# Reordered start-up of the hybrid conv/pool/FFN block: constant loads and their transposes, first w_in units split by halves, PSUM slot plan for the first jobs

A Trainium2 kernel in raw Bass, reviewed for correctness before it was run.

## The reference

~~~python
import jax, jax.numpy as jnp
from jax import lax
import numpy as np
D_MODEL = 1024
BATCH = 1
SEQ = 1024
DEPTH = 1
D_MIX = D_MODEL
D_CONV = D_MIX // 2
N_CONV_HEADS = 8
CONV_WIDTH = 31
D_POOL = D_MIX - D_CONV
POOL_WINDOWS = (2, 4, 8, 16)
N_POOL_GROUPS = len(POOL_WINDOWS)
POOL_GROUP_DIM = D_POOL // N_POOL_GROUPS
D_IN = 2 * D_CONV + D_POOL
D_FF = 2816
FFN_CONV_WIDTH = 3
EPS = 1e-6
kernel_name = "hybrid_conformer_pool_convffn_block"
def _rmsnorm(x, g):
    xf = x.astype(jnp.float32)
    y = xf * lax.rsqrt(jnp.mean(xf * xf, axis=-1, keepdims=True) + EPS)
    return (y * g.astype(jnp.float32)).astype(x.dtype)
def _layernorm(x, g, b):
    xf = x.astype(jnp.float32)
    mu = jnp.mean(xf, axis=-1, keepdims=True)
    xc = xf - mu
    var = jnp.mean(xc * xc, axis=-1, keepdims=True)
    y = xc * lax.rsqrt(var + EPS) * g.astype(jnp.float32) + b.astype(jnp.float32)
    return y.astype(x.dtype)
def _causal_dwconv(x, w, b):
    k, c = w.shape
    y = lax.conv_general_dilated(
        x, w[:, None, :].astype(x.dtype), window_strides=(1,),
        padding=((k - 1, 0),), dimension_numbers=("NWC", "WIO", "NWC"),
        feature_group_count=c)
    return y + b
def _conformer_conv_mixer(a_val, a_gate, conv_w, conv_b, ln_g, ln_b):
    h = a_val * jax.nn.sigmoid(a_gate)
    h = _causal_dwconv(h, conv_w, conv_b)
    h = _layernorm(h, ln_g, ln_b)
    return jax.nn.silu(h)
def _multiscale_pool_mixer(xb, pool_w, pool_scale):
    bsz, s, _ = xb.shape
    xg = xb.reshape(bsz, s, N_POOL_GROUPS, POOL_GROUP_DIM).astype(jnp.float32)
    cs = jnp.cumsum(xg, axis=1)
    pos = jnp.arange(1, s + 1, dtype=jnp.float32)
    outs = []
    for gi, w in enumerate(POOL_WINDOWS):
        c = cs[:, :, gi]
        lag = jnp.pad(c[:, : s - w], ((0, 0), (w, 0), (0, 0)))
        cnt = jnp.minimum(pos, float(w))[None, :, None]
        outs.append((c - lag) / cnt - xg[:, :, gi])
    d = jnp.stack(outs, axis=2).astype(xb.dtype)
    y = jnp.einsum("bsgc,gcd->bsgd", d, pool_w).reshape(bsz, s, D_POOL)
    return y * pool_scale
def setup_inputs(seed: int = 0) -> dict:
    key = jax.random.key(seed)
    ks = jax.random.split(key, 17)
    f32 = jnp.float32
    L = DEPTH
    def nrm(k, shape, scale):
        return jax.random.normal(k, shape, f32) * scale
    return {
        "x": jax.random.normal(ks[0], (BATCH, SEQ, D_MODEL), f32),
        "norm_mix_g": 1.0 + nrm(ks[1], (L, D_MODEL), 0.05),
        "w_in": nrm(ks[2], (L, D_MODEL, D_IN), D_MODEL ** -0.5),
        "conv_a_w": nrm(ks[3], (L, CONV_WIDTH, D_CONV), CONV_WIDTH ** -0.5),
        "conv_a_b": nrm(ks[4], (L, D_CONV), 0.02),
        "ln_a_g": 1.0 + nrm(ks[5], (L, D_CONV), 0.05),
        "ln_a_b": nrm(ks[6], (L, D_CONV), 0.02),
        "pool_w": nrm(ks[7], (L, N_POOL_GROUPS, POOL_GROUP_DIM, POOL_GROUP_DIM), POOL_GROUP_DIM ** -0.5),
        "pool_scale": 1.0 + nrm(ks[8], (L, D_POOL), 0.1),
        "w_out": nrm(ks[9], (L, D_MIX, D_MODEL), D_MIX ** -0.5),
        "norm_ffn_g": 1.0 + nrm(ks[10], (L, D_MODEL), 0.05),
        "w_up": nrm(ks[11], (L, D_MODEL, 2 * D_FF), D_MODEL ** -0.5),
        "conv_f_w": nrm(ks[12], (L, FFN_CONV_WIDTH, D_FF), FFN_CONV_WIDTH ** -0.5),
        "conv_f_b": nrm(ks[13], (L, D_FF), 0.02),
        "w_down": nrm(ks[14], (L, D_FF, D_MODEL), D_FF ** -0.5),
        "norm_final_g": 1.0 + nrm(ks[15], (D_MODEL,), 0.05),
    }
def reference(x, norm_mix_g, w_in, conv_a_w, conv_a_b, ln_a_g, ln_a_b, pool_w,
              pool_scale, w_out, norm_ffn_g, w_up, conv_f_w, conv_f_b, w_down,
              norm_final_g):
    for l in range(DEPTH):
        h = _rmsnorm(x, norm_mix_g[l])
        proj = h @ w_in[l]
        a_val, a_gate, b_in = jnp.split(proj, [D_CONV, 2 * D_CONV], axis=-1)
        ya = _conformer_conv_mixer(a_val, a_gate, conv_a_w[l], conv_a_b[l],
                                   ln_a_g[l], ln_a_b[l])
        yb = _multiscale_pool_mixer(b_in, pool_w[l], pool_scale[l])
        x = x + jnp.concatenate([ya, yb], axis=-1) @ w_out[l]
        h = _rmsnorm(x, norm_ffn_g[l])
        gate, val = jnp.split(h @ w_up[l], 2, axis=-1)
        gate = _causal_dwconv(gate, conv_f_w[l], conv_f_b[l])
        x = x + (jax.nn.silu(gate) * val) @ w_down[l]
    return _rmsnorm(x, norm_final_g)
_drawn_inputs = setup_inputs
def setup_inputs(seed=0):
    import zlib
    import numpy as np
    out = dict(_drawn_inputs(seed))
    spreads = {}
    factors = {'conv_a_b': 3.925, 'ln_a_b': 7.258, 'conv_f_b': 6.64}
    for name, (base, spread) in spreads.items():
        noise = np.random.default_rng([zlib.crc32(name.encode()), seed]).standard_normal(out[name].shape)
        drawn = base * np.exp(spread * noise) if base else spread * noise
        out[name] = __import__('jax').numpy.asarray(drawn.astype(out[name].dtype))
    for name, factor in factors.items():
        out[name] = (out[name] * factor).astype(out[name].dtype)
    return out
~~~

## The kernel before

This version passed the check below.

Parts that the change does not touch are left out, as marked.

~~~python
from contextlib import ExitStack
import concourse.bass as bass
from concourse import mybir
P = 128
BANK = 512
F32 = mybir.dt.float32
F32R = mybir.dt.float32r
ALU = mybir.AluOpType
ACT = mybir.ActivationFunctionType
def hybrid_block(nc, x, norm_mix_g, w_in, conv_a_w, conv_a_b, ln_a_g, ln_a_b, pool_w, pool_scale,
                 w_out, norm_ffn_g, w_up, conv_f_w, conv_f_b, w_down, norm_final_g, out):
    _, SEQ, D = x.shape
    DEPTH, TAPS, D_CONV = conv_a_w.shape
    GROUPS, GDIM = pool_w.shape[1:3]
    D_FF = w_down.shape[1]
    FTAPS = conv_f_w.shape[1]
    WINDOWS = (2, 4, 8, 16)
    EPS = 1e-6
    KT = D // P
    TT = SEQ // P
    HALF = SEQ // 2
    HT = TT // 2
    CT = D_CONV // P
    FT = D_FF // P
    CHUNKS = FT // 2
# ... lines 26 to 29 left out
    out_rows = out.rearrange("b (m p) d -> p (b m) d", p=P)
    w_in_v = w_in[0].rearrange("(k p) n -> p k n", p=P)
    w_out_v = w_out[0].rearrange("(k p) n -> p k n", p=P)
    w_up_v = w_up[0].rearrange("(k p) n -> p k n", p=P)
    w_down_v = w_down[0].rearrange("(k p) n -> p k n", p=P)
    pool_w_v = pool_w[0].rearrange("g c d -> c g d")
    counter = [0]
    def jobs(n):
        counter[0] += n
        return list(range(counter[0] - n, counter[0]))
    SLOT, J = {}, {}
    for key, s in (
            [(("t1", 0), 3), (("t1", 1), 2), (("t1", 2), 1), (("const",), 0), (("t1", 3), 3), (("t1", 4), 2),
             (("t1", 5), 0), (("t1", 6), 3), (("t1", 7), 0)] +
            [(("in", n), (n + 1) % 4) for n in range(2 * CT + 3)] +
            [(("ln", 0, 0), 0), (("ln", 0, 1), 1), (("back", 0, 0), 3), (("back", 0, 1), 0), (("in", 2 * CT + 3), 2)] +
            [(("pool", 0), 3), (("pool", 1), 0), (("pool", 2), 3), (("pool", 3), 0)] +
            [(("out", 0), 1), (("out", 1), 2), (("out", 2), 0), (("t2", 0), 3), (("t2", 1), 1),
             (("ln", 1, 0), 3), (("ln", 1, 1), 0), (("out", 3), 2), (("back", 1, 0), 3), (("back", 1, 1), 0),
             (("out", 4), 1), (("t2", 2), 3), (("t2", 3), 0), (("out", 5), 2), (("t2", 4), 1),
             (("out", 6), 3), (("t2", 5), 2), (("out", 7), 0), (("t2", 6), 3), (("t2", 7), 0)]):
        J[key] = jobs(1)[0]
        SLOT[J[key]] = s
    J_CONST = J["const",]
    J_T1, J_OUT, J_T2 = ([J[kind, m] for m in range(TT)] for kind in ("t1", "out", "t2"))
    J_IN = [J["in", n] for n in range(2 * CT + GROUPS)]
    J_POOL = [J["pool", n] for n in range(GROUPS)]
    J_LN, J_BACK = ([[J[kind, h, b] for b in range(2)] for h in range(2)] for kind in ("ln", "back"))
    F_SLOT = 1
    UPS = 4
    J_FFN = jobs(UPS)[0]
    J_BODY = counter[0]
    BODY = UPS + TT
    SLOT |= {J_FFN + n: (F_SLOT + n) % 4 for n in range(UPS)}
    def up_job(i, r):
        return J_FFN + r if isinstance(i, int) and i == 0 else i * BODY + (J_BODY - BODY + r)
    def down_job(i, m):
        if isinstance(i, int) and i == CHUNKS - 1:
            return J_BODY + i * BODY + m
        return i * BODY + (J_BODY + UPS + m)
    IN_COLS = (0, D_CONV, W2, D_CONV + W2, 2 * D_CONV + W2, 2 * D_CONV)
    OUT_ROWS = (0, 2, 6, 4)
    U_OUT = len(IN_COLS)
    U_FFN = U_OUT + len(OUT_ROWS)
    W_SLOT = (0, 1, 2, 0, 1, 2, 0, 1, 2, 3)
    FFN_SLOT = {"g": 0, "v": 1, "d": 2}
    POOL_UNITS = 2
    HI0, LO0 = 2 * U_FFN, 2 * (U_FFN - POOL_UNITS)
    def ffn_half(kind, i, t):
        if kind == "d":
            return 6 * (CHUNKS - 1) + 5 + t if isinstance(i, int) and i == CHUNKS - 1 else i * 6 + (9 + t)
        o = 2 * t + (kind == "v")
        return 1 + o if isinstance(i, int) and i == 0 else i * 6 + (o - 1)
    def raw_loads(q, par):
        return q * 8 + (16 - 8 * par)
    with ExitStack() as ctx:
        def sb(name, shape, dt=F32):
            return ctx.enter_context(nc.sbuf_tensor(name, shape, dt))
        def sem(name):
            return ctx.enter_context(nc.semaphore(name))
        ROWS = TAPS + 4
        BIAS, LN_G, LN_B, SCALE = range(TAPS, ROWS)
# ... lines 92 to 99 left out
        RING = 4
# ... lines 101 to 107 left out
        IN, FFN, FINAL, LN = range(4)
# ... lines 109 to 114 left out
        with nc.sbuf_tensor("pw_hi", [P, GROUPS, P], F32R) as pw_hi:
            with nc.sbuf_tensor("pw_lo", [P, GROUPS, P], F32R) as pw_lo:
                pass
        gain = sb("gain", [P, D])
        with nc.sbuf_tensor("conv", [P, 2, CT, HALF], F32) as conv:
            with nc.sbuf_tensor("tokens", [P, GROUPS, SEQ], F32) as tokens:
                pass
            with nc.sbuf_tensor("w_hi3", [P, 2 * D], F32R) as w_hi3:
                with nc.sbuf_tensor("w_lo3", [P, 2 * D], F32R) as w_lo3:
# ... lines 124 to 132 left out
        slot = [ctx.enter_context(nc.psum_tensor(f"slot{s}", [P, 2 * BANK], F32)) for s in range(4)]
        def slot_of(n):
            return slot[SLOT[n]]
        consts_loaded = sem("consts_loaded")
# ... lines 137 to 181 left out
        PIECES = ([("t1", m) for m in range(TT)] + [("ya", 0, j) for j in range(CT)] +
# ... lines 183 to 185 left out
        DONE = {piece: n + 1 for n, piece in enumerate(PIECES)}
        LIGHT = {(0, 1): 15, (1, 0): 14, (2, 0): 14, (3, 0): 6, (1, 1): 9, (2, 1): 15, (3, 1): 20}
# ... lines 188 to 191 left out
        WINDOW_STEPS = [sum(2 * (k + 1) for k in range(g, GROUPS)) for g in range(GROUPS)]
        LN_STEPS = 2 * HT + 2
# ... lines 194 to 204 left out
        for m in range(TT):
            read[J_OUT[m]] = (x1_done, m + 1)
            read[J_T2[m]] = (act_lo_done, DONE["t2", m])
        def half_of(buf, columns, t):
            if columns:
                return buf.rearrange("p (k n) -> p k n", k=KT)[:, :, t * P:(t + 1) * P]
            return buf[:, t * D:(t + 1) * D]
        def whole(buf, columns):
            return buf.rearrange("p (k n) -> p k n", k=KT if columns else 2)
        block = ctx.enter_context(nc.Block())
        @block.sync
        def _(sp):
            def load_x(m):
                sp.dma_start(x_sb[:, m, :], x_rows[:, m, :]).then_inc(x_loaded[m], 16)
            def load_gain(src):
                sp.dma_start(gain[:, :], src.broadcast_to([P, D])).then_inc(gain_loaded, 16)
            def load_unit(q):
                if q >= 2 + POOL_UNITS:
                    sp.wait_ge(lo_done, 2 * (q - 2 - POOL_UNITS) + 2)
                elif q >= 2:
                    sp.wait_ge(lo_pool_done, 2 * (q - 2) + 2)
                if q < U_OUT:
                    src = w_in_v[:, :, IN_COLS[q]:IN_COLS[q] + W2]
                else:
                    src = w_out_v[:, OUT_ROWS[q - U_OUT]:OUT_ROWS[q - U_OUT] + 2, :]
                sp.dma_start(whole(raw[:, q % 2, :], q < U_OUT), src).then_inc(raw_loaded[q % 2], 16)
            def load_ffn(kind, i, par):
                if kind == "d":
                    src = w_down_v[:, bass.ds(i * 2, 2), :]
                else:
                    src = w_up_v[:, :, bass.ds(i * W2 + (D_FF if kind == "v" else 0), W2)]
                sp.dma_start(whole(raw[:, par, :], kind != "d"), src).then_inc(raw_loaded[par], 16)
            load_x(0)
            load_gain(norm_mix_g)
            for m in range(1, HT):
                load_x(m)
            load_unit(0)
            load_x(HT)
            load_unit(1)
            for m in range(HT + 1, TT):
                load_x(m)
            for q in range(2, U_FFN):
                load_unit(q)
            sp.wait_ge(pe_done, J_POOL[-1] + 1)
            load_gain(norm_ffn_g)
            sp.wait_ge(lo_done, LO0 - 2)
            load_ffn("g", 0, 0)
            sp.wait_ge(lo_done, LO0)
            load_ffn("v", 0, 1)
            for j in range(CT):
                for h in range(2):
                    sp.wait_ge(conv_done[h], j + 1)
                load_x(HT + j)
            sp.wait_ge(lo_done, LO0 + ffn_half("g", 0, 1))
            load_ffn("g", 1, 0)
            sp.wait_ge(lo_done, LO0 + ffn_half("v", 0, 1))
            load_ffn("v", 1, 1)
            def body(i, par, last=False):
                sp.wait_ge(lo_done, ffn_half("g", i, 1) + LO0)
                load_ffn("d", i - 1, par)
                if not last:
                    sp.wait_ge(lo_done, ffn_half("v", i, 1) + LO0)
                    load_ffn("g", i + 1, 1 - par)
                    sp.wait_ge(lo_done, ffn_half("d", i - 1, 1) + LO0)
                    load_ffn("v", i + 1, par)
            with sp.Fori(1, CHUNKS - 2, 2) as i:
# ... lines 271 to 273 left out
            body(CHUNKS - 1, 1, last=True)
            sp.wait_ge(lo_done, LO0 + ffn_half("v", CHUNKS - 1, 1))
            load_ffn("d", CHUNKS - 1, 0)
            sp.wait_ge(normed, 2 * TT)
            load_gain(norm_final_g.rearrange("(a d) -> a d", a=1))
            for m in range(TT):
                sp.wait_ge(out_ready, m + 1)
                sp.dma_start(out_rows[:, m, :], raw[:, m % 4 // 2, (m % 2) * D:(m % 2 + 1) * D])\
                  .then_inc(stored[m % 4], 16)
            for b in range(4):
                sp.wait_ge(stored[b], 16 * TT // 4)
        @block.gpsimd
        def _(pool):
            nc.gpsimd.memset(ident[:, :], 0.0).then_inc(ident_ready, 1)
            pool.wait_ge(ident_ready, 1)
            nc.gpsimd.affine_select(out=ident[:, :], in_=ident[:, :], compare_op=ALU.not_equal, fill=1.0,
                                    base=0, pattern=[[-1, P]], channel_multiplier=1).then_inc(ident_ready, 1)
            nc.gpsimd.memset(eps[:, :], EPS).then_inc(small_ready, 1)
            for t in range(WINDOWS[-1]):
                nc.gpsimd.memset(inv_count[:, t:t + 1], 1.0 / (t + 1)).then_inc(small_ready, 1)
            def unit_lo(q):
                s, columns = W_SLOT[q], q < U_OUT
                for t in range(2):
                    pool.wait_ge(hi_done, 2 * q + t + 1)
                    nc.gpsimd.tensor_tensor(half_of(w_lo[s][:, :], columns, t),
                                            half_of(raw[:, q % 2, :], columns, t),
                                            half_of(w_hi[s][:, :].bitcast(F32), columns, t),
                                            ALU.subtract).then_inc(lo_pool_done, 1)
            def windows(g, before):
                pool.wait_ge(tokens_ready, GROUPS - g)
                if g == GROUPS - 1:
                    pool.wait_ge(u_done, CT)
                else:
                    pool.wait_ge(d_step, 3 * (GROUPS - 1 - g))
                src = tokens[:, g, :]
                for b in range(g + 1):
                    w, dst = 2 ** b, tmp[:, b % 2, :]
                    if b:
                        pool.wait_ge(window_step, before + 2 * b)
                    nc.gpsimd.tensor_tensor(dst[:, w:SEQ], src[:, w:SEQ], src[:, 0:SEQ - w],
                                            ALU.add).then_inc(window_step, 1)
                    nc.gpsimd.tensor_copy(dst[:, 0:w], src[:, 0:w]).then_inc(window_step, 1)
                    src = dst
            def light_taps(j, h, first=1, end=TAPS):
                pool.wait_ge(first_tap_done, light_first[j, h] + 1)
                for s in range(first, min(end, LIGHT[j, h])):
                    n = light_before[j, h] + s - 1
                    pool.wait_ge(product_done, n + 1)
                    if s > 1:
                        pool.wait_ge(light_step, n)
                    dst = conv[:, h, j, (s if h == 0 else 0):HALF]
                    nc.gpsimd.tensor_tensor(dst, dst, prod[:, n % RING, (s if h == 0 else 0):HALF],
                                            ALU.add).then_inc(light_step, 1)
            for q in range(POOL_UNITS):
                unit_lo(q)
            light_taps(0, 1)
            light_taps(1, 0)
            light_taps(2, 0)
            light_taps(3, 0)
            windows(3, 0)
            windows(2, WINDOW_STEPS[3])
            light_taps(1, 1, 1, 5)
            light_taps(1, 1, 5)
            windows(1, WINDOW_STEPS[2])
            windows(0, WINDOW_STEPS[1])
            light_taps(2, 1)
            light_taps(3, 1)
        @block.scalar
        def _(act):
            act.dma_start(raw_rows[0:TAPS, :], conv_a_w[0]).then_inc(consts_loaded, 16)
            for r, v in ((BIAS, conv_a_b), (LN_G, ln_a_g), (LN_B, ln_a_b), (SCALE, pool_scale)):
                act.dma_start(raw_rows[r:r + 1, :], v).then_inc(consts_loaded, 16)
            act.dma_start(raw_frows[0:FTAPS, :], conv_f_w[0]).then_inc(consts_loaded, 16)
            act.dma_start(raw_frows[FTAPS:FTAPS + 1, :], conv_f_b).then_inc(consts_loaded, 16)
            act.dma_start(pw_raw, pool_w_v).then_inc(pool_w_loaded, 16)
            def norm_std(row, m):
                n = row * TT + m + 1
                act.wait_ge(squares_done, n - 1)
                squares = (z_sb if row == IN else tmp)[:, m % 2, :]
                nc.scalar.activation(squares, x_sb[:, m, :], ACT.Square,
                                     accum_out=sumsq[:, row, m:m + 1]).then_inc(squares_done, 1)
                act.wait_ge(squares_done, n)
                nc.scalar.activation(std[:, row, m:m + 1], sumsq[:, row, m:m + 1], ACT.Sqrt,
                                     bias=eps[:, 0:1], scale=1.0 / D).then_inc(std_done, 1)
            def transposed_hi(n, m):
                act.wait_ge(pe_done, n + 1)
                nc.scalar.activation(act_hi[:, :, m * P:(m + 1) * P],
                                     slot_of(n)[:, :].rearrange("p (k n) -> p k n", k=KT),
                                     ACT.Copy).then_inc(act_hi_done, 1)
            def unit_hi(q, last_user=None):
                act.wait_ge(raw_loaded[q % 2], raw_loads(q, q % 2))
                if last_user is not None:
                    act.wait_ge(pe_done, last_user + 1)
                s, columns = W_SLOT[q], q < U_OUT
                for t in range(2):
                    nc.scalar.activation(half_of(w_hi[s][:, :], columns, t),
                                         half_of(raw[:, q % 2, :], columns, t), ACT.Copy).then_inc(hi_done, 1)
            act.wait_ge(small_ready, 1)
            for m in range(TT):
                act.wait_ge(x_loaded[m], 16)
                norm_std(IN, m)
                if m >= 1:
                    transposed_hi(J_T1[m - 1], m - 1)
                if m == 3:
                    act.wait_ge(pe_done, J_CONST + 1)
                    consts = slot_of(J_CONST)
                    nc.scalar.activation(chan[:, :, :], consts[:, 0:CT * ROWS]
                                         .rearrange("p (c r) -> p c r", c=CT), ACT.Copy).then_inc(chan_ready, 1)
                    nc.scalar.activation(fchan[:, :, :], consts[:, BANK:BANK + FT * (FTAPS + 1)]
                                         .rearrange("p (c r) -> p c r", c=FT), ACT.Copy).then_inc(chan_ready, 1)
                if m in (4, 5):
                    unit_hi(m - 4)
            transposed_hi(J_T1[TT - 1], TT - 1)
            act.wait_ge(pool_w_loaded, 16)
            act.wait_ge(normed, TT)
            nc.scalar.activation(pw_hi[:, :, :], pw_raw, ACT.Copy).then_inc(pw_done, 1)
            def gate_sigmoid(j):
                n = J_IN[2 * j + 1]
                act.wait_ge(pe_done, n + 1)
                if j >= 2:
                    act.wait_ge(u_done, j - 1)
                nc.scalar.activation(tmp[:, j % 2, :], slot_of(n)[:, :], ACT.Sigmoid).then_inc(sig_done, 1)
            def pool_tokens(g):
                n = J_IN[2 * CT + GROUPS - 1 - g]
                act.wait_ge(pe_done, n + 1)
                nc.scalar.activation(tokens[:, g, :], slot_of(n)[:, :], ACT.Copy).then_inc(tokens_ready, 1)
            def light_products(j, h, first=0, end=TAPS):
                if first == 0:
                    act.wait_ge(u_done, j + 1)
# ... lines 403 to 405 left out
                for s in range(max(first, 1), min(end, LIGHT[j, h])):
# ... lines 407 to 410 left out
                    nc.scalar.activation(prod[:, n % RING, a - h * HALF:HALF], u[:, j, a - s:(h + 1) * HALF - s],
                                         ACT.Copy, scale=chan[:, j, TAPS - 1 - s:TAPS - s]).then_inc(product_done, 1)
            def ln_z(h):
                a = h * HT
                act.wait_ge(ln_step, LN_STEPS * h + 2 * HT)
                nc.scalar.activation(std[:, LN, a:a + HT], mean_var[:, a:a + HT, 1], ACT.Sqrt,
                                     bias=eps[:, 0:1]).then_inc(ln_std_done, 1)
# ... lines 418 to 423 left out
            def ln_silu(h):
                for j in range(CT):
                    n = J_BACK[h][j // 2]
                    y = slot_of(n)[:, (j % 2) * BANK:(j % 2 + 1) * BANK]
                    act.wait_ge(pe_done, n + 1)
                    nc.scalar.activation(y, y, ACT.Silu, scale=chan[:, j, LN_G:LN_G + 1],
                                         bias=chan[:, j, LN_B:LN_B + 1]).then_inc(silu_done, 1)
                    act.wait_ge(silu_done, h * CT + j + 1)
                    nc.scalar.activation(act_hi[:, j, h * HALF:(h + 1) * HALF], y,
                                         ACT.Copy).then_inc(act_hi_done, 1)
            unit_hi(2)
            gate_sigmoid(0)
# ... lines 436 to 459 left out
            def difference_hi(n):
                g = GROUPS - 1 - n
                act.wait_ge(d_step, 3 * (n + 1))
                nc.scalar.activation(act_hi[:, CT + g, :], tokens[:, g, :], ACT.Copy).then_inc(act_hi_done, 1)
            for n in range(GROUPS - 1):
                difference_hi(n)
            unit_hi(8, J_IN[2 * CT + 3])
            difference_hi(GROUPS - 1)
            def pool_output(n):
                g = GROUPS - 1 - n
                act.wait_ge(pe_done, J_POOL[n] + 1)
                nc.scalar.activation(act_hi[:, CT + g, :], slot_of(J_POOL[n])[:, :], ACT.Copy,
                                     scale=chan[:, g, SCALE:SCALE + 1]).then_inc(act_hi_done, 1)
            pool_output(0)
            pool_output(1)
# ... lines 475 to 482 left out
            def ffn_hi(kind, i, t, q, par, last_user=None):
                act.wait_ge(raw_loaded[par], raw_loads(q, par))
                if last_user is not None:
                    act.wait_ge(pe_done, last_user + 1)
                nc.scalar.activation(half_of(w_hi[FFN_SLOT[kind]][:, :], kind != "d", t),
                                     half_of(raw[:, par, :], kind != "d", t), ACT.Copy).then_inc(hi_done, 1)
            def t2_std(m):
                act.wait_ge(x1_done, m + 1)
                if m >= 2:
                    act.wait_ge(pe_done, J_T2[m - 2] + 1)
                norm_std(FFN, m)
            t2_std(0)
# ... lines 495 to 516 left out
            def body(i, par, first=False, last=False):
# ... lines 518 to 523 left out
                for t in range(2):
                    f = i * 2 + t
                    gate, value = up_job(i, 2 * t), up_job(i, 2 * t + 1)
                    c = fchan[:, f, :] if isinstance(i, int) else fchan[:, bass.ds(f, 1), :].squeeze(1)
                    act.wait_ge(pe_done, gate + 1)
                    if not first:
                        act.wait_ge(gv_lo_done, i * 2 + (t - 1))
# ... lines 531 to 539 left out
                    act.wait_ge(gated, i * 2 + (t + 1))
                    nc.scalar.activation(gv_hi[:, par, t, :], tmp[:, t, :], ACT.Copy).then_inc(gv_hi_done, 1)
            body(0, 0, first=True)
            with act.Fori(1, CHUNKS - 2, 2) as i:
# ... lines 544 to 547 left out
            for t in range(2):
                ffn_hi("d", CHUNKS - 1, t, U_FFN + 3 * CHUNKS - 1, 0, down_job(CHUNKS - 2, TT - 1))
            act.wait_ge(gv_lo_done, FT)
            for m in range(TT):
                act.wait_ge(x2_done, m + 1)
                norm_std(FINAL, m)
        @block.vector
        def _(dve):
# ... lines 556 to 569 left out
            def transposed_lo(n, m, count):
                dve.wait_ge(act_hi_done, count)
                cols = slice(m * P, (m + 1) * P)
                nc.vector.tensor_tensor(act_lo[:, :, cols], slot_of(n)[:, :].rearrange("p (k n) -> p k n", k=KT),
                                        act_hi[:, :, cols].bitcast(F32), ALU.subtract).then_inc(act_lo_done, 1)
            def unit_lo(q):
                s, columns = W_SLOT[q], q < U_OUT
                for t in range(2):
                    dve.wait_ge(hi_done, 2 * q + t + 1)
                    nc.vector.tensor_tensor(half_of(w_lo[s][:, :], columns, t),
                                            half_of(raw[:, q % 2, :], columns, t),
# ... lines 581 to 674 left out
            def yb_lo(n):
                g = GROUPS - 1 - n
                dve.wait_ge(act_hi_done, DONE["yb", n])
                nc.vector.scalar_tensor_tensor(act_lo[:, CT + g, :], slot_of(J_POOL[n])[:, :],
                                               chan[:, g, SCALE:SCALE + 1], act_hi[:, CT + g, :].bitcast(F32),
                                               ALU.mult, ALU.subtract).then_inc(act_lo_done, 1)
            unit_lo(2)
            dve.wait_ge(normed, TT)
            dve.wait_ge(chan_ready, 2)
            make_u(0)
            dve.wait_ge(u_done, 1)
# ... lines 686 to 744 left out
            def ffn_lo(kind, i, t, par):
                s = FFN_SLOT[kind]
                dve.wait_ge(hi_done, ffn_half(kind, i, t) + HI0)
                nc.vector.tensor_tensor(half_of(w_lo[s][:, :], kind != "d", t),
                                        half_of(raw[:, par, :], kind != "d", t),
                                        half_of(w_hi[s][:, :].bitcast(F32), kind != "d", t),
                                        ALU.subtract).then_inc(lo_done, 1)
            for m in range(HT + 1, TT):
                x1(m)
# ... lines 754 to 761 left out
            def gate(i, t):
# ... lines 763 to 766 left out
                for s in (1, 2):
                    if s == 2:
                        dve.wait_ge(gate_one, i * 2 + (t + 1))
                    nc.vector.scalar_tensor_tensor(tmp[:, t, s:SEQ], ps[:, 0:SEQ - s],
                                                   c[:, FTAPS - 1 - s:FTAPS - s], tmp[:, t, s:SEQ],
                                                   ALU.mult, ALU.add).then_inc(gate_one if s == 1 else gate_taps, 1)
            def gate_times_value(i, t):
                dve.wait_ge(gate_silu, i * 2 + (t + 1))
                dve.wait_ge(pe_done, up_job(i, 2 * t + 1) + 1)
                nc.vector.tensor_tensor(tmp[:, t, :], tmp[:, t, :], slot[(F_SLOT + 2 * t + 1) % 4][:, :],
                                        ALU.mult).then_inc(gated, 1)
            def gv_low(i, t, par):
                dve.wait_ge(gv_hi_done, i * 2 + (t + 1))
                nc.vector.tensor_tensor(gv_lo[:, par, t, :], tmp[:, t, :], gv_hi[:, par, t, :].bitcast(F32),
                                        ALU.subtract).then_inc(gv_lo_done, 1)
            def add_down(i, m):
                dve.wait_ge(pe_done, down_job(i, m) + 1)
                if isinstance(i, int) and i == 0:
                    dve.wait_ge(normed, 2 * TT)
# ... lines 786 to 788 left out
                nc.vector.tensor_tensor(x_sb[:, m, :], x_sb[:, m, :], slot[(F_SLOT + m) % 4][:, :],
                                        ALU.add).then_inc(x2_done if last else x_added, 1)
            def body(i, par, down=True, last=False):
                gpar, vpar = (par, 1 - par) if down else (0, 1)
                if down:
# ... lines 794 to 831 left out
        def _(pe):
            last_in = {}
            def slot_read(n):
                if SLOT[n] in last_in:
                    pe.wait_ge(*read[last_in[SLOT[n]]])
                last_in[SLOT[n]] = n
            def three_passes(out_ap, st, mv, first, last):
# ... lines 839 to 844 left out
            def constants():
                pe.wait_ge(consts_loaded, 16 * 7)
                slot_read(J_CONST)
                ps = slot_of(J_CONST)
# ... lines 849 to 851 left out
                R = FTAPS + 1
                for c in range(FT):
                    mm = nc.tensor.transpose(ps[:, BANK + c * R:BANK + (c + 1) * R],
                                             raw_frows[0:R, c * P:(c + 1) * P], ident[0:R, 0:R])
                mm.then_inc(pe_done, 1)
            def transpose_tile(n, m, count):
                slot_read(n)
                pe.wait_ge(normed, count)
                for k in range(KT):
                    mm = nc.tensor.transpose(slot_of(n)[:, k * P:(k + 1) * P], tmp[:, m % 2, k * P:(k + 1) * P],
                                             ident[:, :])
                mm.then_inc(pe_done, 1)
            pe.wait_ge(ident_ready, 2)
            for m in range(HT + 1):
                if m == 3:
                    constants()
                transpose_tile(J_T1[m], m, m + 1)
            def column_part(ps, s, t, h):
                w = [whole(b[s][:, :], True)[:, :, t * P:(t + 1) * P] for b in (w_hi, w_lo)]
                for k in range(KT):
                    mm = three_passes(ps[:, bank[h]], [b[:, k, :] for b in w],
                                      [a[:, k, bank[h]] for a in act], k == 0, k == KT - 1)
                return mm
            def column_tile(ps, s, t):
                column_part(ps, s, t, 0)
                column_part(ps, s, t, 1).then_inc(pe_done, 1)
            order = [(2 * (j // 2) + b, j % 2) for j in range(CT) for b in range(2)] + [(4, 1), (4, 0), (5, 1), (5, 0)]
            def in_projection(n):
                q, t = order[n]
                slot_read(J_IN[n])
                pe.wait_ge(lo_done, 2 * (q - POOL_UNITS) + t + 1)
                column_tile(slot_of(J_IN[n]), W_SLOT[q], t)
            for n in range(2):
                slot_read(J_IN[n])
                pe.wait_ge(lo_pool_done, 2 * n + 1)
                pe.wait_ge(act_lo_done, DONE["t1", HT - 1])
                column_part(slot_of(J_IN[n]), W_SLOT[n], 0, 0)
                for m in ((5, 6), (7,))[n]:
                    transpose_tile(J_T1[m], m, m + 1)
            pe.wait_ge(act_lo_done, DONE["t1", TT - 1])
            for n in range(2):
                column_part(slot_of(J_IN[n]), W_SLOT[n], 0, 1).then_inc(pe_done, 1)
            for n in range(2):
                pe.wait_ge(lo_pool_done, 2 * n + 2)
                slot_read(J_IN[2 + n])
                column_tile(slot_of(J_IN[2 + n]), W_SLOT[n], 1)
            def ln_to_tokens(h):
                pe.wait_ge(conv_done[h], CT)
                for b in range(2):
                    n = J_LN[h][b]
                    slot_read(n)
                    for i in range(2):
                        for j in range(CT):
                            cols = slice((2 * b + i) * P, (2 * b + i + 1) * P)
                            mm = nc.tensor.transpose(slot_of(n)[:, i * BANK + j * P:i * BANK + (j + 1) * P],
                                                     conv[:, h, j, cols], ident[:, :])
                    mm.then_inc(pe_done, 1)
            def ln_back(h):
                pe.wait_ge(z_done, HT * (h + 1))
                for b in range(2):
                    n = J_BACK[h][b]
                    slot_read(n)
                    for jj in range(2):
                        for i in range(HT):
                            at = (i % 2) * BANK + (2 * b + jj) * P
                            mm = nc.tensor.transpose(slot_of(n)[:, jj * BANK + i * P:jj * BANK + (i + 1) * P],
                                                     z_sb[:, i // 2, at:at + P], ident[:, :])
                    mm.then_inc(pe_done, 1)
            def out_units(m, rs, first=False, last=False):
                n = J_OUT[m]
# ... lines 922 to 924 left out
                for r in rs:
                    q, k0 = U_OUT + r, OUT_ROWS[r]
                    made = ("ya", m // HT, CT - 1) if r < 2 else ("yb", 2 * r - 3)
                    pe.wait_ge(act_lo_done, DONE[made])
                    pe.wait_ge(lo_done, 2 * (q - POOL_UNITS) + 2)
                    for kk in range(2):
                        for h in range(2):
# ... lines 932 to 936 left out
                if last:
                    mm.then_inc(pe_done, 1)
            def out_projection(m):
                out_units(m, (0, 1, 2, 3), True, True)
# ... lines 941 to 946 left out
            slot_read(J_IN[-1])
            pe.wait_ge(lo_done, 2 * (q - POOL_UNITS) + t + 1)
            column_part(slot_of(J_IN[-1]), W_SLOT[q], t, 0)
            ln_back(0)
            column_part(slot_of(J_IN[-1]), W_SLOT[q], t, 1).then_inc(pe_done, 1)
            def pool_product(n):
                g = GROUPS - 1 - n
                slot_read(J_POOL[n])
                pe.wait_ge(act_lo_done, DONE["diff", n])
                for h in range(2):
                    mm = three_passes(slot_of(J_POOL[n])[:, bank[h]], (pw_hi[:, g, :], pw_lo[:, g, :]),
                                      [a[:, CT + g, bank[h]] for a in act], True, True)
                mm.then_inc(pe_done, 1)
            out_units(0, (0, 1), first=True)
            pe.wait_ge(pw_done, 2)
            pool_product(0)
            pool_product(1)
# ... lines 964 to 988 left out
            def up(i, t, kind, first=False):
# ... lines 990 to 992 left out
                elif isinstance(i, int) and i == 1:
                    pe.wait_ge(gate_taps if kind == "g" else gated, t + 1)
                else:
                    pe.wait_ge(x_added, i * TT + (r + UPS - 2 * TT + 1))
                pe.wait_ge(lo_done, ffn_half(kind, i, t) + LO0)
                column_tile(slot[(F_SLOT + r) % 4], FFN_SLOT[kind], t)
            def down(i, par):
                last = isinstance(i, int) and i == CHUNKS - 1
                for m in range(TT):
                    if m < UPS:
                        if last:
                            pe.wait_ge(x_added, i * TT + (m - UPS + 1))
                        else:
                            pe.wait_ge(gated if m % 2 else gate_taps, i * 2 + (2 + m // 2 + 1))
                    else:
                        pe.wait_ge(x2_done if last else x_added, (0 if last else i * TT) + (m - UPS + 1))
                    if m == 0:
                        pe.wait_ge(lo_done, ffn_half("d", i, 1) + LO0)
                        pe.wait_ge(gv_lo_done, i * 2 + 2)
                    cols = slice(m * P, (m + 1) * P)
                    for kk in range(2):
                        for h in range(2):
                            mm = three_passes(slot[(F_SLOT + m) % 4][:, bank[h]],
                                              [b[:, par, kk, cols] for b in (gv_hi, gv_lo)],
                                              [whole(b[FFN_SLOT["d"]][:, :], False)[:, kk, bank[h]]
                                               for b in (w_hi, w_lo)], kk == 0, kk == 1)
                    mm.then_inc(pe_done, 1)
            def body(i, par):
                for t in range(2):
                    up(i, t, "g")
                    up(i, t, "v")
                down(i - 1, 1 - par)
            pe.wait_ge(act_lo_done, DONE["t2", HT - 1])
            for r, kind in enumerate("gv"):
                slot_read(J_FFN + r)
                pe.wait_ge(lo_done, LO0 + ffn_half(kind, 0, 0))
                column_part(slot_of(J_FFN + r), FFN_SLOT[kind], 0, 0)
                t2(TT - 2 + r)
            pe.wait_ge(act_lo_done, DONE["t2", TT - 1])
            for r, kind in enumerate("gv"):
                column_part(slot_of(J_FFN + r), FFN_SLOT[kind], 0, 1).then_inc(pe_done, 1)
            up(0, 1, "g", first=True)
            up(0, 1, "v", first=True)
# ... lines 1036 to 1043 left out
_INS = ["x", "norm_mix_g", "w_in", "conv_a_w", "conv_a_b", "ln_a_g", "ln_a_b", "pool_w", "pool_scale",
        "w_out", "norm_ffn_g", "w_up", "conv_f_w", "conv_f_b", "w_down", "norm_final_g"]
def kernel(**inputs):
# ... lines 1047 to 1052 left out
    for name in _INS:
        a = np.ascontiguousarray(inputs[name])
        arrays[f"in_{name}"] = a
        args.append(nc.dram_tensor(f"in_{name}", a.shape, mybir.dt.from_np(a.dtype), kind="ExternalInput").ap())
    out = nc.dram_tensor("out_0", inputs["x"].shape, F32, kind="ExternalOutput").ap()
# ... lines 1058 to 1061 left out
~~~

## The change

The change shortens the start of the kernel. The small constant loads move from the Activation queue to the end of the first loads on the SP queue. Their transposes move behind the eight `t1` tiles, so the tensor engine no longer waits for them early. The first two `w_in` units are split into hi and lo parts half by half, both first halves before both second halves, so the first two projections can start sooner. The PSUM slot table follows the new order, and the `hi_done` and `lo_pool_done` counts of the first two units follow it through `half_count`.

~~~diff
--- before.py
+++ after.py
@@ -38,10 +38,10 @@
         counter[0] += n
         return list(range(counter[0] - n, counter[0]))
     SLOT, J = {}, {}
     for key, s in (
-            [(("t1", 0), 3), (("t1", 1), 2), (("t1", 2), 1), (("const",), 0), (("t1", 3), 3), (("t1", 4), 2),
-             (("t1", 5), 0), (("t1", 6), 3), (("t1", 7), 0)] +
+            [(("t1", 0), 3), (("t1", 1), 2), (("t1", 2), 1), (("t1", 3), 0), (("t1", 4), 2),
+             (("t1", 5), 3), (("t1", 6), 0), (("t1", 7), 3), (("const",), 0)] +
             [(("in", n), (n + 1) % 4) for n in range(2 * CT + 3)] +
             [(("ln", 0, 0), 0), (("ln", 0, 1), 1), (("back", 0, 0), 3), (("back", 0, 1), 0), (("in", 2 * CT + 3), 2)] +
             [(("pool", 0), 3), (("pool", 1), 0), (("pool", 2), 3), (("pool", 3), 0)] +
             [(("out", 0), 1), (("out", 1), 2), (("out", 2), 0), (("t2", 0), 3), (("t2", 1), 1),
@@ -73,8 +73,10 @@
     U_FFN = U_OUT + len(OUT_ROWS)
     W_SLOT = (0, 1, 2, 0, 1, 2, 0, 1, 2, 3)
     FFN_SLOT = {"g": 0, "v": 1, "d": 2}
     POOL_UNITS = 2
+    def half_count(q, t):
+        return 2 * t + q + 1 if q < 2 else 2 * q + t + 1
     HI0, LO0 = 2 * U_FFN, 2 * (U_FFN - POOL_UNITS)
     def ffn_half(kind, i, t):
         if kind == "d":
             return 6 * (CHUNKS - 1) + 5 + t if isinstance(i, int) and i == CHUNKS - 1 else i * 6 + (9 + t)
@@ -221,9 +223,9 @@
             def load_unit(q):
                 if q >= 2 + POOL_UNITS:
                     sp.wait_ge(lo_done, 2 * (q - 2 - POOL_UNITS) + 2)
                 elif q >= 2:
-                    sp.wait_ge(lo_pool_done, 2 * (q - 2) + 2)
+                    sp.wait_ge(lo_pool_done, half_count(q - 2, 1))
                 if q < U_OUT:
                     src = w_in_v[:, :, IN_COLS[q]:IN_COLS[q] + W2]
                 else:
                     src = w_out_v[:, OUT_ROWS[q - U_OUT]:OUT_ROWS[q - U_OUT] + 2, :]
@@ -238,12 +240,17 @@
             load_gain(norm_mix_g)
             for m in range(1, HT):
                 load_x(m)
             load_unit(0)
-            load_x(HT)
             load_unit(1)
-            for m in range(HT + 1, TT):
+            for m in range(HT, TT):
                 load_x(m)
+            sp.dma_start(raw_rows[0:TAPS, :], conv_a_w[0]).then_inc(consts_loaded, 16)
+            for r, v in ((BIAS, conv_a_b), (LN_G, ln_a_g), (LN_B, ln_a_b), (SCALE, pool_scale)):
+                sp.dma_start(raw_rows[r:r + 1, :], v).then_inc(consts_loaded, 16)
+            sp.dma_start(raw_frows[0:FTAPS, :], conv_f_w[0]).then_inc(consts_loaded, 16)
+            sp.dma_start(raw_frows[FTAPS:FTAPS + 1, :], conv_f_b).then_inc(consts_loaded, 16)
+            sp.dma_start(pw_raw, pool_w_v).then_inc(pool_w_loaded, 16)
             for q in range(2, U_FFN):
                 load_unit(q)
             sp.wait_ge(pe_done, J_POOL[-1] + 1)
             load_gain(norm_ffn_g)
@@ -290,16 +297,14 @@
                                     base=0, pattern=[[-1, P]], channel_multiplier=1).then_inc(ident_ready, 1)
             nc.gpsimd.memset(eps[:, :], EPS).then_inc(small_ready, 1)
             for t in range(WINDOWS[-1]):
                 nc.gpsimd.memset(inv_count[:, t:t + 1], 1.0 / (t + 1)).then_inc(small_ready, 1)
-            def unit_lo(q):
-                s, columns = W_SLOT[q], q < U_OUT
-                for t in range(2):
-                    pool.wait_ge(hi_done, 2 * q + t + 1)
-                    nc.gpsimd.tensor_tensor(half_of(w_lo[s][:, :], columns, t),
-                                            half_of(raw[:, q % 2, :], columns, t),
-                                            half_of(w_hi[s][:, :].bitcast(F32), columns, t),
-                                            ALU.subtract).then_inc(lo_pool_done, 1)
+            def half_lo(q, t):
+                s = W_SLOT[q]
+                pool.wait_ge(hi_done, half_count(q, t))
+                nc.gpsimd.tensor_tensor(half_of(w_lo[s][:, :], True, t), half_of(raw[:, q, :], True, t),
+                                        half_of(w_hi[s][:, :].bitcast(F32), True, t),
+                                        ALU.subtract).then_inc(lo_pool_done, 1)
             def windows(g, before):
                 pool.wait_ge(tokens_ready, GROUPS - g)
                 if g == GROUPS - 1:
                     pool.wait_ge(u_done, CT)
@@ -323,10 +328,11 @@
                         pool.wait_ge(light_step, n)
                     dst = conv[:, h, j, (s if h == 0 else 0):HALF]
                     nc.gpsimd.tensor_tensor(dst, dst, prod[:, n % RING, (s if h == 0 else 0):HALF],
                                             ALU.add).then_inc(light_step, 1)
-            for q in range(POOL_UNITS):
-                unit_lo(q)
+            for t in range(2):
+                for q in range(POOL_UNITS):
+                    half_lo(q, t)
             light_taps(0, 1)
             light_taps(1, 0)
             light_taps(2, 0)
             light_taps(3, 0)
@@ -339,14 +345,8 @@
             light_taps(2, 1)
             light_taps(3, 1)
         @block.scalar
         def _(act):
-            act.dma_start(raw_rows[0:TAPS, :], conv_a_w[0]).then_inc(consts_loaded, 16)
-            for r, v in ((BIAS, conv_a_b), (LN_G, ln_a_g), (LN_B, ln_a_b), (SCALE, pool_scale)):
-                act.dma_start(raw_rows[r:r + 1, :], v).then_inc(consts_loaded, 16)
-            act.dma_start(raw_frows[0:FTAPS, :], conv_f_w[0]).then_inc(consts_loaded, 16)
-            act.dma_start(raw_frows[FTAPS:FTAPS + 1, :], conv_f_b).then_inc(consts_loaded, 16)
-            act.dma_start(pw_raw, pool_w_v).then_inc(pool_w_loaded, 16)
             def norm_std(row, m):
                 n = row * TT + m + 1
                 act.wait_ge(squares_done, n - 1)
                 squares = (z_sb if row == IN else tmp)[:, m % 2, :]
@@ -359,32 +359,34 @@
                 act.wait_ge(pe_done, n + 1)
                 nc.scalar.activation(act_hi[:, :, m * P:(m + 1) * P],
                                      slot_of(n)[:, :].rearrange("p (k n) -> p k n", k=KT),
                                      ACT.Copy).then_inc(act_hi_done, 1)
+            def half_hi(q, t):
+                s, columns = W_SLOT[q], q < U_OUT
+                nc.scalar.activation(half_of(w_hi[s][:, :], columns, t),
+                                     half_of(raw[:, q % 2, :], columns, t), ACT.Copy).then_inc(hi_done, 1)
             def unit_hi(q, last_user=None):
                 act.wait_ge(raw_loaded[q % 2], raw_loads(q, q % 2))
                 if last_user is not None:
                     act.wait_ge(pe_done, last_user + 1)
-                s, columns = W_SLOT[q], q < U_OUT
                 for t in range(2):
-                    nc.scalar.activation(half_of(w_hi[s][:, :], columns, t),
-                                         half_of(raw[:, q % 2, :], columns, t), ACT.Copy).then_inc(hi_done, 1)
+                    half_hi(q, t)
             act.wait_ge(small_ready, 1)
             for m in range(TT):
                 act.wait_ge(x_loaded[m], 16)
                 norm_std(IN, m)
                 if m >= 1:
                     transposed_hi(J_T1[m - 1], m - 1)
-                if m == 3:
-                    act.wait_ge(pe_done, J_CONST + 1)
-                    consts = slot_of(J_CONST)
-                    nc.scalar.activation(chan[:, :, :], consts[:, 0:CT * ROWS]
-                                         .rearrange("p (c r) -> p c r", c=CT), ACT.Copy).then_inc(chan_ready, 1)
-                    nc.scalar.activation(fchan[:, :, :], consts[:, BANK:BANK + FT * (FTAPS + 1)]
-                                         .rearrange("p (c r) -> p c r", c=FT), ACT.Copy).then_inc(chan_ready, 1)
-                if m in (4, 5):
-                    unit_hi(m - 4)
+                if 2 <= m < 6:
+                    act.wait_ge(raw_loaded[m % 2], 16)
+                    half_hi(m % 2, m // 2 - 1)
             transposed_hi(J_T1[TT - 1], TT - 1)
+            act.wait_ge(pe_done, J_CONST + 1)
+            consts = slot_of(J_CONST)
+            nc.scalar.activation(chan[:, :, :], consts[:, 0:CT * ROWS]
+                                 .rearrange("p (c r) -> p c r", c=CT), ACT.Copy).then_inc(chan_ready, 1)
+            nc.scalar.activation(fchan[:, :, :], consts[:, BANK:BANK + FT * (FTAPS + 1)]
+                                 .rearrange("p (c r) -> p c r", c=FT), ACT.Copy).then_inc(chan_ready, 1)
             act.wait_ge(pool_w_loaded, 16)
             act.wait_ge(normed, TT)
             nc.scalar.activation(pw_hi[:, :, :], pw_raw, ACT.Copy).then_inc(pw_done, 1)
             def gate_sigmoid(j):
@@ -862,10 +864,8 @@
                                              ident[:, :])
                 mm.then_inc(pe_done, 1)
             pe.wait_ge(ident_ready, 2)
             for m in range(HT + 1):
-                if m == 3:
-                    constants()
                 transpose_tile(J_T1[m], m, m + 1)
             def column_part(ps, s, t, h):
                 w = [whole(b[s][:, :], True)[:, :, t * P:(t + 1) * P] for b in (w_hi, w_lo)]
                 for k in range(KT):
@@ -882,18 +882,19 @@
                 pe.wait_ge(lo_done, 2 * (q - POOL_UNITS) + t + 1)
                 column_tile(slot_of(J_IN[n]), W_SLOT[q], t)
             for n in range(2):
                 slot_read(J_IN[n])
-                pe.wait_ge(lo_pool_done, 2 * n + 1)
+                pe.wait_ge(lo_pool_done, half_count(n, 0))
                 pe.wait_ge(act_lo_done, DONE["t1", HT - 1])
                 column_part(slot_of(J_IN[n]), W_SLOT[n], 0, 0)
                 for m in ((5, 6), (7,))[n]:
                     transpose_tile(J_T1[m], m, m + 1)
+            constants()
             pe.wait_ge(act_lo_done, DONE["t1", TT - 1])
             for n in range(2):
                 column_part(slot_of(J_IN[n]), W_SLOT[n], 0, 1).then_inc(pe_done, 1)
             for n in range(2):
-                pe.wait_ge(lo_pool_done, 2 * n + 2)
+                pe.wait_ge(lo_pool_done, half_count(n, 1))
                 slot_read(J_IN[2 + n])
                 column_tile(slot_of(J_IN[2 + n]), W_SLOT[n], 1)
             def ln_to_tokens(h):
                 pe.wait_ge(conv_done[h], CT)
~~~

## The check

The check is the build for the chip, then a run in the instruction-level simulator with its race detector on. The run must end, and the outputs must be finite and agree with the reference within bounds. The ways it can end:

A. it passes
B. a data race: two accesses to the same memory (SBUF, PSUM or DRAM) that nothing orders, a PSUM bank conflict among them
C. a semaphore race: a wait that different increments can meet, or an increment or clear that is not ordered with a wait and can change what the wait sees
D. deadlock or hang: instructions wait on each other for ever, whether the build finds the cycle, the simulator stops, or the run times out
E. NaN or inf turns up in an output or on the way
F. wrong values: finite, but they differ from the reference by more than the check allows
G. a read of memory that was never written or still holds another tile's data, or an access out of bounds
H. the build refuses the kernel: no space, an operand or instruction that the hardware rules do not allow, or a check of the builder such as low-precision accumulation
I. the chip stops the program with an error

## The review, before the run

**Job numbers against PE order.** The table now gives `t1` 0..7 the jobs 0..7, `const` 8, `in0` 9 and `in1` 10. PE runs t1 0–4, the first half of in0, t1 5 and 6, the first half of in1, t1 7, `constants()`, then the second halves of in0 and in1. Those first halves do not increment, so `pe_done` rises in job order. The ACT wait `J_CONST + 1` is 9 and arrives after `transposed_hi(J_T1[TT - 1], ...)`, which waits for 8.

**PSUM slots.** `slot_read` waits for the reader of the slot's previous job.
- t1,4 (slot 2) follows t1,1, and t1,5 (slot 3) follows t1,0.
- t1,6 (slot 0) follows t1,3, and t1,7 (slot 3) follows t1,5.
- const (slot 0) follows t1,6. in0 (slot 1) follows t1,2, and in1 (slot 2) follows t1,4.
- in2 (slot 3) follows t1,7. in3 (slot 0) follows const, whose reader entry already existed because t1,5 needed it before.

While in0 and in1 sit half done in slots 1 and 2, the transposes touch only slots 0 and 3. The two halves of a projection use separate banks, so no open accumulation group is disturbed.

**hi/lo counts.** ACT emits halves at m = 2, 3, 4, 5 as (0,0), (1,0), (0,1), (1,1). `half_count` gives 1, 2, 3, 4 for these. Pool emits its subtractions in the same order. PE waits 1 and 2 for the first halves and 3 and 4 for the second, which match. `unit_hi(2)` produces 5 and 6, which `2 * q + t + 1` on DVE expects.

**Reuse of raw.** `load_unit(2)` waits for `lo_pool_done` 3, the last reader of `raw[:, 0]`. `load_unit(3)` waits for 4, the last reader of `raw[:, 1]`. ACT's wait of 16 on `raw_loaded[0]` at m = 4 is unambiguous, because the next load of that buffer depends on that very half. PE reading half 0 of a weight while ACT or Pool fills half 1 touches disjoint columns, and the old version allowed that overlap too.

**Deadlock.** in0 needs `act_lo_done` 4 and `lo_pool_done` 1. The first needs t1,3 and the second needs ACT's m = 2 trip, so neither needs t1,5. t1,7 needs t1,5 lowered, which ACT serves at m = 6. Const needs t1,6 lowered, served at m = 7 after `norm_std(IN, 7)`. ACT no longer blocks on const inside the loop. SP has no wait before the constant loads. No cycle appears.

**Constant loads.** Seven DMAs of 16 still meet `16 * 7`, and `pool_w_loaded` still has one producer. All of them are issued without a wait, as before, and the readers still wait. DVE waits `chan_ready` 2 before `make_u(0)`. ACT's later reads of `chan` are ordered through `u_done`. `pw_hi` overlays `gain` and still waits `normed` TT.

**Least trusted place.** The allocations of `raw_rows`, `raw_frows` and `pw_raw` are not shown and may overlay other buffers. The constants are now read later, so only writes that used to follow `const` and now precede it matter. Those are the writes to `w_hi[0..1]` and `w_lo[0..1]`. `pw_raw` cannot lie there, since even the old code read it after those writes. At 11 KiB, `raw_frows` does not fit one 8 KiB weight buffer. If it is overlaid at all, the 16 KiB `conv` or `tokens` area is more natural, and its writers come after const through `chan_ready` or later `pe_done` counts.

**Numerics, dtypes, names.** The arithmetic is unchanged. `half_count` is defined in the outer scope, and Pool's removed `unit_lo` has no remaining caller there.

Chances: A 92, B 3, C 1, D 2, E 0.5, F 0.5, G 0.5, H 0.5, I 0.

Forecast: A

## The result

The version passed the check.

## Which parts matter

Each of these was run through the same check:

- the change without its part at lines 225 to 246 (from `sp.wait_ge(lo_pool_done, 2 * (q - 2) + 2)`) of the kernel before: failed with a data race ("RaceCondition: Single-core race (core 0) / WRITE(raw) without proper synchronization with prior op READ(raw) which is Activation instruction #17, but this WRITE is only synchronized with Activation instructions through #13. The current op is SDMA packets on HWDGE queue of SP (qSPDynamicHW) engines 0,1,2,3,4,5,6,7,8,9,10,11,12,13,14,15 (#11 on engine 0). / Prior Instruction I-570 : ACT Activation wait:S[raw_loaded0]>=16 out=[dt.float32r@w_hi0_set+128:[[2048, 128], [256, 8], [1, 128]]] in=[dt.float32@raw_set+128:[[4096, 128], [256, 8], [1, 128]], 0, 1, 0] ")
- the change without its part at lines 294 to 348 (from `def unit_lo(q):`) of the kernel before: failed with a data race ("RaceCondition: Single-core race (core 0) / WRITE(conv) without proper synchronization with prior op WRITE(conv) that updates consts_loaded to 16, but this WRITE only waited on consts_loaded >= 0. Both are SDMA packets (numbered per (queue, engine) ring, over the whole run, in the order their producers registered them): prior is packets on HWDGE queue of Activation (qActDynamicHW) engines 0 (#0 on engine 0); current is packets on HWDGE queue of SP (qSPDynamicHW) engines 0 (#11 on engine 0): different DMA queues, and nothing but a waited semaphore orders p")
- the change without its part at lines 377 to 867 (from `if m == 3:`) of the kernel before: deadlocked ("DeadlockException: Deadlock detected! / simulate(): machine quiescent with 12 timeline(s) still parked — deadlock: /   core 0 I-1335: parked on SemWait { wait: SyncWait { sync_type: semaphore, id: 126, ant_name: Some("std_done"), wait_mode: sem_ge_imm, wait_value: Some(5), wait_reg: None }, receive_overhead_ns: 7 }")

## Why

**Reuse of `raw[:, 0]`.** Three parties meet when this buffer is first reloaded: the SP load of unit 2, ACT's `half_hi` reads and Pool's `half_lo` reads. In the new order, Pool's four subtractions are (0,0), (1,0), (0,1), (1,1). `half_count(0, 1)` is 3, so `load_unit(2)` waits for the last reader of unit 0.

The old formula gives 2, which (1,0) already reaches. The part left out in the first run holds this wait and also SP's new load order and constant loads, so in that run no queue issues the constants; before that can matter, the run reports WRITE(raw) against READ(raw) by "Activation instruction #17", synchronized only "through #13". Counting ACT's instructions from one:
- Trip 0 has two instructions and trip 1 has three.
- Trips 2, 3 and 4 have four each, and each ends in a `half_hi`.
- #13 is therefore `half_hi(1, 0)` and #17 is `half_hi(0, 1)`. The printed offset of 128 elements is that second half.

**Second unit.** `half_count(1, 1)` is 4, the same as the old formula, so only the wait of `load_unit(2)` had to change.

**One issuer for the constants.** The loads must leave ACT when they enter SP. With the Pool and ACT hunk left out, both queues issue them, and the detector reports two writes of `conv`. The SP packet #11 is the first constant load, because eight `x` tiles, one gain and two units take #0 to #10. This also shows that the first `conv_a_w` load lands in memory named `conv`.

In the full change, `pe.wait_ge(consts_loaded, 16 * 7)` orders the transposes after all seven loads. The `chan` and `fchan` copies come only after `pe_done` 9, and DVE passes `chan_ready` 2 before `make_u(0)`. The passing run reports no race with a later writer of `conv`.

**Position of the constants.** The table makes `const` job 8, and PE emits it after t1,7. ACT waits for `J_CONST + 1`, which is 9, after its loop.

With the third part left out, ACT waits for that 9 in trip 3, while the old and the new `constants()` both exist on PE. In ACT's code order, this wait precedes `norm_std(IN, 4)`, the fifth increment of `std_done`. The parked instruction waits for exactly `std_done` 5; its engine is not printed. PE cannot bring `pe_done` to 9. Before t1,4 it has at most t1,0 to t1,3 and one `constants()`, so 5. t1,4 needs `normed` 5, which needs that same fifth `std_done`. ACT and the normalisation therefore wait for each other.

**PE waits on halves.** The first halves wait for counts 1 and 2 and the second halves for 3 and 4, in Pool's order. Each count names the subtraction that wrote the columns read.

**Slots.** While in0 and in1 stand half done in slots 1 and 2, t1,5 to t1,7 and `const` use only slots 3 and 0. Each reuse of a slot by these start-up jobs passes `slot_read`.

**What is not settled.** No run isolates the slot table, the PE half counts or Pool's order; the second run stops on the duplicated loads first. The old PE waits would probably only be later, since in1 would wait for 3 before in2 reads unit 0's second half; not run. Where `raw_frows` and `pw_raw` lie is not printed. The passing run shows their accesses ordered, not by which line.

## On a chip

No chip run is shown, and a simulator pass does not show that the start-up became shorter. The seven constant DMAs share `consts_loaded`; the Trainium skill's DMA page says that intermediate values do not tell which data landed, but the code waits for the full total of 112, so this point does not rest on timing.

## The review in hindsight

The review forecast A and was right. The deciding step was counting Pool's subtractions against the waits: "`load_unit(2)` waits for `lo_pool_done` 3, the last reader of `raw[:, 0]`". The first run with a part left out fails exactly there when the count is 2. The deadlock paragraph also noted that "ACT no longer blocks on const inside the loop", which is the wait that hangs the third run.

Its doubt about overlays was well placed. Its guess that the `conv` area is more natural was made for `raw_frows`; the second run shows it for the first `conv_a_w` load.

One step was incomplete. It said that the writes which used to follow `const` and now precede it are "the writes to `w_hi[0..1]` and `w_lo[0..1]`". In the old ACT loop, `transposed_hi` for tiles 3 and up, and `norm_std` for tiles 4 and up, also came after the `const` wait of trip 3. Writes to `act_hi`, `z_sb` and, behind them, `act_lo` and `tmp` therefore moved ahead of it too. An overlay on one of those was not ruled out by the list; the passing run closes it.

## What to carry to other kernels

When a loop over units and halves is interleaved, recompute every wait that counts its increments, including the DMA that reloads the source buffer: a total that was "last reader" in the old order may name an earlier reader in the new one. When a job moves later in one engine's stream, move the waits for it on the other engines as well, or an early wait can stand in front of the work that the job depends on. When loads move to another queue, check that the old issue is gone, because two queues writing the same bytes are not ordered unless a waited semaphore orders them, and issuing both from one queue does not replace that wait.
